# A change to a kernel

A Trainium2 kernel in raw Bass. Each change is traced through the code before it is run; then its result is given, and at the end why.

## The inputs

From the reference program:

~~~python
D_MODEL = 1024
BATCH = 1
SEQ = 512
DEPTH = 2
GRID_W = 64
CTX_LEN = 256
N_BRANCH = 4
BRANCH_W = D_MODEL // 2
GDN_HEADS = 4
GDN_DK = BRANCH_W // GDN_HEADS
GDN_DV = BRANCH_W // GDN_HEADS
GDN_CONV = 4
GDN_CHUNK = 64
HY_W = BRANCH_W
HY_ORDER = 2
HY_CONV = 3
HY_EMB = 33
HY_BANDS = (HY_EMB - 1) // 2
HY_FH = 64
HY_DECAY_TARGET = 1e-2
HY_FAST_PCT = 0.3
HY_SLOW_PCT = 1.5
HY_MIN_DECAY = math.log(HY_DECAY_TARGET) / HY_SLOW_PCT
HY_MAX_DECAY = math.log(HY_DECAY_TARGET) / HY_FAST_PCT
GQA_HEADS = 4
GQA_KV = 2
GQA_HD = BRANCH_W // GQA_HEADS
DIFF_HEADS = 4
DIFF_HD = BRANCH_W // DIFF_HEADS
DIFF_QK = DIFF_HD // 2
Q_BLOCK = 128
ROPE_THETA = 10000.0
EPS = 1e-6
ALPHA = (2.0 * DEPTH) ** 0.25
BETA = (8.0 * DEPTH) ** -0.25
N_IN = (3 * GDN_HEADS * GDN_DK + 4 * GDN_HEADS + BRANCH_W + 4 * HY_W + 2 * GQA_HEADS * GQA_HD + 2 * GQA_KV * GQA_HD
        + 4 * DIFF_HEADS * DIFF_QK + DIFF_HEADS * DIFF_HD + BRANCH_W + N_BRANCH * D_MODEL)
F32 = jnp.float32
~~~

The reference program's inputs, by name, type and shape:

~~~text
x: float32 [1, 512, 1024]
c: float32 [1, 1024]
ctx: float32 [1, 256, 1024]
c_ctx: float32 [1024]
w_ada: float32 [2, 1024, 3072]
b_ada: float32 [2, 3072]
w_in: float32 [2, 1024, 11792]
gdn_conv: float32 [2, 4, 1536]
gdn_a_log: float32 [2, 2, 4]
gdn_dt_bias: float32 [2, 2, 4]
gdn_norm: float32 [2, 128]
hy_conv: float32 [2, 3, 1536]
hy_w1: float32 [2, 33, 64]
hy_b1: float32 [2, 64]
hy_w2: float32 [2, 64, 64]
hy_b2: float32 [2, 64]
hy_w3: float32 [2, 64, 64]
hy_b3: float32 [2, 64]
hy_w4: float32 [2, 64, 2048]
hy_freq: float32 [2, 64]
hy_bias: float32 [2, 2, 512]
gqa_qn: float32 [2, 128]
gqa_kn: float32 [2, 128]
diff_lam: float32 [2, 4, 64]
diff_norm: float32 [2, 128]
w_br: float32 [2, 4, 512, 1024]
w_out: float32 [2, 1024, 1024]
ln_g: float32 [2, 1024]
ln_b: float32 [2, 1024]
~~~

## The kernel

This version passes the check below. Parts that the changes do not touch are left out, as marked.

~~~python
import math
from contextlib import ExitStack
import numpy as np
import concourse.bass as bass
from concourse import mybir
D = 1024
LAT, CTX = 512, 256
TOK = LAT + CTX
DEPTH = 2
BW = D // 2
HEADS, HD = 4, 128
KV = 2
# ... lines 13 to 17 left out
P = 128
KT = D // P
LT, CT = LAT // P, CTX // P
NT = LT + CT
# ... lines 22 to 24 left out
LEVELS = 7
# ... lines 26 to 34 left out
C_ID, C_LE, C_GT, C_GE, C_LT, C_ONE, C_SWAP, C_EPS = range(8)
# ... lines 36 to 262 left out
FILTER_LOADS = 2 + LT * LT + 2 * CT
HELD = 5
OUT_AT = CONV_OF[STREAM.index((DEPTH - 1, "out", 0, 0))]
CLASS = 4
# ... lines 267 to 274 left out
class Lane:
    def __init__(self, eng, sems):
        self.eng, self.sems = eng, sems
        self.made, self.due, self.pieces, self.owner = {}, {}, 0, {}
    def done(self, ins, name):
        ins.then_inc(self.sems[name], 1)
        self.made[name] = self.made.get(name, 0) + 1
    def own(self, name):
        self.eng.wait_ge(self.sems[name], self.made[name])
    def step(self, ins, name):
        self.done(ins, name)
        self.own(name)
    def take(self, name, n=1):
        self.due[name] = self.due.get(name, 0) + n
        self.eng.wait_ge(self.sems[name], self.due[name])
# ... lines 290 to 298 left out
def trunk(nc, A, out):
    es = ExitStack()
    with es:
        def sb(name, shape, dt=f32, stack=es):
            return stack.enter_context(nc.sbuf_tensor("t_" + name, shape, dt))
        names = ("stream_used", "w_hi", "w_ready", "fence_pe", "fence_act", "fence_dve", "act_step", "dve_step",
                 "ada_silu", "ada_row", "ada_t", "ada_mod",
                 "f_mlp", "f_arg", "f_sin", "f_h4", "f_sd", "f_w4", "f_fo", "f_oc", "f_ev", "f_stage",
                 "ln_var", "ln_sd", "ln_n", "ln_x", "ln_t", "ln_u", "ln_split",
# ... lines 308 to 314 stand in the diff
                 "mg_sil", "mg_y", "mg_sg", "mg_br", "mg_acc", "gl_mm", "gl_ev",
                 "hy_z1", "hy_tr", "hy_z", "hy_oc", "hy_ps", "hy_h", "hy_y", "hy_iv", "hy_inv",
                 "at_xw", "at_sq", "at_sw", "at_sum", "at_rs", "at_qk", "at_vc", "at_vt", "at_vtok",
# ... lines 318 to 321 left out
        sems = {n: es.enter_context(nc.semaphore(n)) for n in names}
# ... lines 323 to 330 left out
        ps = es.enter_context(nc.psum_tensor("ps", [P, 8, 512], f32))
# ... lines 332 to 357 left out
        with ExitStack() as m:
            mask_f = sb("mask_f", [P, 2 * LEVELS * P], stack=m)
        whi, wlo = sb("whi", [P, CONV, 1024], f32r), sb("wlo", [P, CONV, 1024], f32r)
        cst = sb("cst", [P, 8, P])
        masks = sb("masks", [P, 2, LEVELS - 1, 64], u8)
# ... lines 363 to 372 left out
        ident, ones, swap = cst[:, C_ID, :], cst[:, C_ONE, :], cst[:, C_SWAP, :]
        eps = cst[:, C_EPS, 0:1]
        eps128 = cst[:, C_EPS, 1:2]
        ident64 = cst[:, C_EPS, 64:P]
        near = slice(0, 64), slice(64, P)
# ... lines 378 to 384 left out
        w4 = net[:, 5 * TOK + 256:5 * TOK + 256 + 2048]
        abT = oT_flat[0:16, 2048:2048 + TOK]
# ... lines 387 to 392 stand in the diff
            mrow = sb("mrow", [2, 2, 512], stack=m)
            bada = sb("bada", [2, 2, 512], stack=m)
# ... lines 395 to 406 left out
        with ExitStack() as m:
            qT, kT = sb("g_qT", [P, HEADS, TOK], stack=m), sb("g_kT", [P, HEADS, TOK], stack=m)
            gtok = sb("gtok", [P, NT, BW], stack=m)
# ... lines 410 to 412 left out
            ec = sb("ec", [P, 5, NT * 8], stack=m)
            gsc = sb("gsc", [P, 4, NT * 8], stack=m)
            ssq = sb("ssq", [P, 4, NT * HEADS], stack=m)
# ... lines 416 to 421 left out
            with ExitStack() as m2:
                grp = sb("grp", [P, 2, 7, BW], stack=m2)
        ktok = acc[:, 0:NT * BW].rearrange("p (i w) -> p i w", i=NT)
        vtok = acc[:, NT * BW:2 * NT * BW].rearrange("p (i w) -> p i w", i=NT)
# ... lines 426 to 440 left out
        with ExitStack() as m:
            aq = sb("aq", [P, HEADS, TOK], stack=m)
            ak = sb("ak", [P, HEADS, TOK], stack=m)
# ... lines 444 to 448 left out
            asc = sb("asc", [P, 2, NT * HEADS], stack=m)
# ... lines 450 to 539 left out
        def chunk(t, d):
            return ((4, 5, 0, 1, 2, 3), (5, 4, 3, 2, 1, 0))[d][t]
# ... lines 542 to 549 left out
        def by_head(x):
            return x.rearrange("p (h c) -> p h c", h=HEADS)
        def over_heads(m):
            return m.unsqueeze(1).broadcast_to([m.shape[0], HEADS, m.shape[1]])
# ... lines 554 to 576 left out
        def _(sp):
# ... lines 578 to 780 left out
            sp.wait_ge(sems["st_h"], 16 * (NT + LT + 1))
# ... lines 782 to 799 left out
        def _(pe):
            ln = Lane(pe, sems)
            at, nslot, spectra, freed, owner = [0], [0], [0], {}, {}
            def claim(*banks):
                for b in banks:
                    if b in owner:
                        name, n = owner.pop(b)
                        pe.wait_ge(sems[name], n)
            def lend(name, *banks):
                freed[name] = freed.get(name, 0) + 1
                for b in banks:
                    owner[b] = (name, freed[name])
# ... lines 812 to 824 left out
            def heads(bank, lhs, rhs):
                for h in range(HEADS):
                    c = slice(h * P, (h + 1) * P)
                    last = pe.matmul(ps[:, bank, c], lhs(h, c), rhs(h, c), start=True, stop=True)
                return last
# ... lines 830 to 836 left out
            def blocks(bank, lhs, rhs, apart=None, whole=False, lv=LEVELS):
                if lv <= IN_DVE:
                    return small_blocks(bank, lhs, rhs, whole)
                for h in range(HEADS):
                    c = slice(h * 64, h * 64 + 64)
                    for k in range(2) if apart is None else (apart,):
                        m = k if apart is None else 1 - k
                        a = slice(h * P + near[m].start, h * P + near[m].stop) if whole else c
                        last = pe.matmul(ps[near[m], bank, c], lhs[near[k], a], rhs[near[k], c], start=True, stop=True)
                return last
            def turn(bank, src):
                for h in range(HEADS):
                    last = pe.transpose(ps[:, bank, h * P:(h + 1) * P], src[:, h * P:(h + 1) * P], ident)
                return last
# ... lines 851 to 915 left out
            def open_layer(l):
                g = groups(l)
                def taps(x, t):
                    st, t0, nt, o = g[x]
# ... lines 920 to 927 left out
                for kind, a, b in opening(l):
# ... lines 929 to 957 left out
                    if kind == "blk":
                        st, t0, nt, o = g[a]
# ... lines 960 to 1006 left out
            def half(nt, r, w, z_of, name):
                nb = nt // 2
# ... lines 1009 to 1014 left out
            def gdn_project(l, gates):
# ... lines 1016 to 1028 left out
                for j in range(12):
# ... lines 1030 to 1032 left out
                    if j == 0:
                        pe.wait_ge(sems["ab_w"], l + 1)
                        claim(6, 7)
                        for a, b in segs(True):
                            for k in range(KT):
                                c = slice(k * 16, (k + 1) * 16)
# ... lines 1039 to 1042 left out
                    if j == 1:
                        pe.wait_ge(sems["ab_f"], l + 1)
                        claim(7)
                        for t in range(NT):
                            last = pe.transpose(ps[:, 7, t * 16:(t + 1) * 16], abT[:, t * P:(t + 1) * P],
                                                cst[0:16, C_ID, 0:16])
                        ln.done(last, "ab_t")
                        lend("ab_act", 7)
                    if j == 6:
                        pe.wait_ge(sems["ab_g"], l + 1)
                        claim(5)
                        for x, c in enumerate((C_LE, C_GT, C_GE, C_LT, C_ONE)):
                            last = pe.matmul(ps[:, 5, 48 * x:48 * x + 48], cst[:, c, :], gs[:, 9, :], start=True, stop=True)
# ... lines 1056 to 1061 left out
                for h in range(HEADS):
                    spread(lambda t: ktok[:, t, h * P:(h + 1) * P], NT, 1 + h % 3, "k_t", "k_t_ok")
                ln.take("k_t_ok", HEADS)
            def gdn_scan(l):
                freed["g_s"] = freed.get("g_s", 0) + 1
                def decays(t):
# ... lines 1068 to 1075 stand in the diff
                        tok = slice(chunk(t, d) * P, (chunk(t, d) + 1) * P)
# ... lines 1077 to 1105 stand in the diff
                    for lv in range(1, LEVELS):
                        for d in range(2 if lv > 1 else 0):
# ... lines 1108 to 1114 stand in the diff
                        if lv == 4 and t + 1 < NT:
                            k_by_k(t + 1)
                        if lv == LEVELS - 1:
                            for d in range(2):
                                tok = slice(cc[d] * P, (cc[d] + 1) * P)
                                pe.wait_ge(sems["g_s"], 11 * l + 1 + (2 * (t - 1) + d + 1 if t else 0))
                                claim(3 * d + 2)
# ... lines 1122 to 1129 stand in the diff
                            ln.take("g_q_ok")
                            ln.take("g_y")
                            if lv < LEVELS - 1:
                                claim(B + 2)
                                ln.done(blocks(B + 2, grp[:, d, 3, 256:512], grp[:, d, 5, :], lv=lv), "g_p")
                                lend("g_x", B + 2)
                            if lv <= IN_DVE:
                                lend("g_y")
                                continue
                            claim(B + 1)
                            ln.done(blocks(B + 1, grp[:, d, 5, :], grp[:, d, 3, 256:512],
                                           1 - d if lv == LEVELS - 1 else None), "g_pt")
                            lend("g_y", B + 1)
                        if lv == 1:
                            for d in range(2):
                                if d and t and (l == 0 or chunk(t - 1, 1) < LT):
                                    within_chunk(1)
# ... lines 1147 to 1162 stand in the diff
                    for d in range(2):
                        B = 3 * d
                        ln.take("g_y")
                        ln.take("g_yf")
                        ln.take("g_r")
                        claim(B + 2)
                        ln.done(heads(B + 2, lambda h, c: grp[:, d, 4, c], lambda h, c: grp[:, d, 0, c]), "g_vn")
                        lend("g_vn_ok", B + 2)
                    yield
                    for d in range(2):
                        B, tok = 3 * d, slice(cc[d] * P, (cc[d] + 1) * P)
                        if outs[d]:
                            claim(B)
# ... lines 1176 to 1182 stand in the diff
                            ln.take("g_ktail")
                            claim(3 * d + 2)
                            ln.done(heads(3 * d + 2, lambda h, c: ktail[:, d, c], lambda h, c: grp[:, d, 0, c]), "g_su")
                            lend("g_s", 3 * d + 2)
                    for d in range(2):
                        if outs[d] and (d == 0 or t + 1 == NT):
                            within_chunk(d)
                    yield
            def out_norm(l, tok):
                ln.take("on_x", tiles(l == 0))
                for h in range(HEADS):
                    spread(lambda t: tok[:, t, h * P:(h + 1) * P], tiles(l == 0), 2 + h % 2, "on_t", "on_ok")
# ... lines 1195 to 1214 left out
            def hyena(l):
                full = l == 0
                def to_tok(o, j, conv, i=2):
# ... lines 1218 to 1221 left out
                    spread(lambda t: tokens_of(hcv[:, j % 2, :], 0, LT, t) if t < LT else
                           tokens_of(hcv[:, j % 2, :], LAT, CT, t - LT), tiles(full), i, "hy_tr", "hy_z")
# ... lines 1224 to 1465 left out
        def _(act):
            ln = Lane(act, sems)
            nslot, stage, high, units, odd, used = [0], [0], [0], [0], [0], [0]
            def split_next():
# ... lines 1470 to 1473 left out
                act.activation(conv_slot(c)[0], raw[:, s % RAW, :], ACT.Copy).then_inc(sems["w_hi"], 1)
# ... lines 1475 to 1531 left out
            def run(o, i, f, **kw):
                return act.activation(o, i, f, **kw)
# ... lines 1534 to 1547 left out
            def open_layer(l):
                if l == 0:
                    act.wait_ge(sems["ld_c"], 16)
                    ln.done(run(cs[:, :, :], craw[:, :, :], ACT.Silu), "ada_silu")
                    act.dma_start(cst[:, 0:1, :], A["cst"][:, 0:1, :]).then_inc(sems["ld_const"], 16)
                    act.dma_start(sel[:, :, :], A["sel"]).then_inc(sems["ld_const"], 16)
                    act.wait_ge(sems["ld_par"], 96)
                for kind, a, b in opening(l):
                    if kind == "net":
# ... lines 1557 to 1565 left out
                        if a == 2 and l == 0:
                            act.dma_start(cst[:, 1:8, :], A["cst"][:, 1:8, :]).then_inc(sems["ld_c"], 16)
# ... lines 1568 to 1571 left out
                            act.dma_start(mask_f[:, :], A["masks"]).then_inc(sems["ld_h"], 16)
# ... lines 1573 to 1575 left out
                    if kind == "blk":
                        st, t0, nt, o = groups(l)[a]
# ... lines 1578 to 1591 left out
                    if kind == "put":
                        st, t0, nt, o = groups(l)[a]
# ... lines 1594 to 1626 left out
            def gdn_project(l, evacs):
                def tok(j):
                    if j < 4:
                        return
                    h, dst = j % 4, ktok if j < 8 else vtok
                    ln.take("kv_t")
                    ln.done(run(dst[:, :, h * P:(h + 1) * P],
                                slot(2 + j % 2)[:, 0:TOK].rearrange("p (t c) -> p t c", t=NT), ACT.Copy), "kv_tok")
                for j in range(12):
# ... lines 1636 to 1638 left out
                    ln.done(run(folded(gcv[:, j % 2, 0:w], full), next_wide(full), ACT.Copy,
                                scale=par[:, 4 * j + 1:4 * j + 2]), "cv_tap")
                    ln.take("cv_done")
                    if j < 4:
                        ln.step(run(qT[:, j, 0:w], gcv[:, j % 2, 0:w], ACT.Silu), "act_step")
                        ln.lag("q_sum", 2)
                        ln.done(run(gsq[:, j % 2, 0:w], qT[:, j, 0:w], ACT.Square), "q_sq")
                    else:
                        ln.done(run(gsl[:, j % 2, :], gcv[:, j % 2, :], ACT.Silu), "cv_silu")
                    tok(j - 1)
                    if j == 2:
# ... lines 1650 to 1652 left out
                        ln.done(run(gsc[:, 0, :].rearrange("p (t c) -> p t c", t=NT), ab[:, :, 8:16], ACT.Sigmoid),
                                "ab_act")
                    if j == 6:
                        act.wait_ge(sems["cum_ps"], l + 1)
                        ln.done(run(ec[:, :, :], ps[:, 5, 0:240].rearrange("p (x c) -> p x c", x=5), ACT.Exp),
                                "cum_exp")
                    if j == 10:
                        act.wait_ge(sems["k_sum"], l + 1)
                        run(ssq[:, 2, :], ssq[:, 0, :], ACT.Sqrt, scale=float(HD), bias=eps128)
                        ln.done(run(ssq[:, 3, :], ssq[:, 1, :], ACT.Sqrt, bias=eps), "k_sd")
                for _ in range(2):
                    next(evacs)
                tok(11)
                for h in range(HEADS):
                    ln.take("k_t")
                    ln.done(run(kT[:, h, :], slot(1 + h % 3)[:, 0:TOK], ACT.Copy), "k_t_ok")
                run(bst[:, 0, 0, 0:1], eps, ACT.Exp)
            def gdn_scan(l):
                def decays():
# ... lines 1672 to 1681 stand in the diff
                        r = near[1 - d] if lv == LEVELS - 1 else slice(0, P)
                        ln.done(run(grp[r, d, 5, 0:256], ps[r, 3 * d + 1, 0:256], ACT.Copy), "g_q_ok")
                        if lv == LEVELS - 1:
                            act.wait_ge(sems["g_y"], 2 * LEVELS * (NT * l + t) + 2 * LEVELS - 3 + d)
# ... lines 1686 to 1732 stand in the diff
                        ln.done(run(grp[:, d, 0, :], ps[:, 3 * d + 2, :], ACT.Copy), "g_vn_ok")
                    yield
                    if t + 1 < NT:
                        q_of(t + 1, 1)
                    yield
            def out_norm(l, ss, w, evacs, staged):
                n = HEADS * tiles(l == 0)
                for _ in segs(l == 0):
                    next(evacs)
                ln.take("on_ss")
                ln.done(run(ss[:, 1, 0:n], ss[:, 0, 0:n], ACT.Sqrt, scale=1.0 / HD, bias=eps), "on_sd")
                for _ in evacs:
                    last = "the tiles behind the last round"
                for h in range(HEADS):
                    if staged and h == 1:
                        for i in range(2):
                            act.wait_ge(gl_st[i], 16 * ((units[0] + 1 - i) // 2))
                    ln.take("on_t")
                    ln.done(run(oT[:, h, 0:width(l == 0)], slot(2 + h % 2)[:, 0:width(l == 0)], ACT.Copy, scale=w),
                            "on_ok")
# ... lines 1753 to 1771 left out
            def conv_tap(l, ftile, j, last=False):
# ... lines 1773 to 1779 left out
                ln.done(run(folded(hcv[:, j % 2, 0:w], l == 0), s, ACT.Copy, scale=par[:, c:c + 1]), "cv_tap")
            def hyena(l):
                w = width(l == 0)
                def tok(j, i=2):
                    nt = tiles(l == 0)
                    ln.take("hy_tr")
                    ln.done(run(z[:, 0:nt, j * P:(j + 1) * P],
                                slot(i)[:, 0:w].rearrange("p (t c) -> p t c", t=nt), ACT.Copy), "hy_z")
                def results(st, j):
                    t0, nt, parts = (LT, CT, 2) if st else (0, LT, CLASS)
                    o0 = inverse_at(st, j)
                    ln.done(run(oT[:, j, t0 * P:(t0 + nt) * P].rearrange("p (s r) -> p r s", r=parts),
                                ps_flat[:, o0:o0 + nt * P].rearrange("p (r s) -> p r s", r=parts), ACT.Copy), "hy_inv")
# ... lines 1793 to 1982 left out
        def _(dve):
# ... lines 1984 to 1990 left out
            def tt(o, a, b, op):
                return dve.tensor_tensor(o, a, b, op)
            def ts(o, a, s1, s2, op0, op1=None):
                if op1 is None:
                    return dve.tensor_scalar(o, a, s1, None, op0)
                return dve.tensor_scalar(o, a, s1, s2, op0, op1)
            def stt(o, a, s, b, op0, op1):
                return dve.scalar_tensor_tensor(out=o, in0=a, scalar=s, in1=b, op0=op0, op1=op1)
            def step(ins):
                ln.step(ins, "dve_step")
# ... lines 2001 to 2074 left out
            def open_layer(l):
                g = groups(l)
                dve.wait_ge(sems["ld_par"], 256 if l else 96)
                def taps(x, t):
                    st, t0, nt, o = g[x]
# ... lines 2080 to 2092 left out
                for kind, a, b in opening(l):
# ... lines 2094 to 2113 left out
                    if kind == "blk":
                        st, nt, n = g[a][0], g[a][2], stage[0]
# ... lines 2116 to 2157 left out
            def conv(i, cv, full, taps, c0, signal):
                ln.take("cv_tap")
                for x in range(taps):
# ... lines 2161 to 2163 left out
                    for e, lo, hi, a, b in shifted(full, x - 1):
                        ins = stt(cv[:, a:b], ps[:, 2 * i + e, lo:hi], w, cv[:, a:b], ALU.mult, ALU.add)
                    ln.step(ins, signal if x == taps - 1 else "dve_step")
            def gdn_project(l):
                full = l == 0
                dve.wait_ge(sems["ld_part"], 16 * (4 * l + 1))
                step(dve.memset(ssq[:, 0, :], 1.0))
                split(wab[:, :], wab_hi[:, :], wab_lo[:, :], "ab_w")
                def late(j):
                    if j < 4:
                        ln.take("q_sum")
                        t = tiles(full)
                        dst = ssq[:, 0, :].rearrange("p (t h) -> p t h", h=HEADS)[:, 0:t, j]
                        ln.done(dve.tensor_copy(dst, ps[:, 4 + 2 * (j % 2), 0:t]), "q_sum_ok")
                kh = ktok.rearrange("p i (h d) -> p (i h) d", h=HEADS)
                g = [gs[:, i, :] for i in range(10)]
                def dirs(x, d):
                    return x.rearrange("p (t d h) -> p t d h", t=NT, d=2)[:, :, d, :]
                def log_decay_argument():
# ... lines 2183 to 2187 left out
                    step(ts(g[1], g[0], -1.0, None, ALU.mult))
                    step(ts(g[3], g[0], 0.0, None, ALU.max))
                    ln.done(tt(g[2], g[0], g[1], ALU.max), "ab_z")
                def log_decay():
                    dve.wait_ge(sems["ab_act"], l + 1)
                    step(ts(g[5], g[4], 2.0, None, ALU.add))
                    step(dve.reciprocal(g[5], g[5]))
                    step(tt(g[6], g[4], g[5], ALU.mult))
                    step(tt(g[7], g[6], g[6], ALU.mult))
                    step(ts(g[9], g[7], 1.0 / 19, 1.0 / 17, ALU.mult, ALU.add))
                    for c in range(7, -1, -1):
                        step(tt(g[9], g[9], g[7], ALU.mult))
                        step(ts(g[9], g[9], 1.0 / (2 * c + 1), None, ALU.add))
                    step(tt(g[9], g[9], g[6], ALU.mult))
                    step(stt(g[9], g[9], 2.0, g[3], ALU.mult, ALU.add))
                    ea = gs[:, 8, 0:8].unsqueeze(1).broadcast_to([P, NT, 8])
                    g9 = g[9].rearrange("p (t c) -> p t c", t=NT)
                    step(tt(g9, g9, ea, ALU.mult))
                    ln.done(ts(g[9], g[9], -1.0, None, ALU.mult), "ab_g")
                for j in range(12):
# ... lines 2208 to 2218 left out
                    if j == 9:
                        ln.take("kv_tok", 4)
                        step(tt(gtok[:, :, :], ktok, ktok, ALU.mult))
                        sq = gtok[:, :, :].rearrange("p i (h d) -> p (i h) d", h=HEADS)
                        ln.step(dve.tensor_reduce(ssq[:, 1, :], sq, AX.X, ALU.add), "k_sum")
                    if j == 10:
# ... lines 2225 to 2231 stand in the diff
                        step(dve.reciprocal(ssq[:, 2:4, :], ssq[:, 2:4, :]))
# ... lines 2233 to 2241 stand in the diff
                    c = chunk(t, d)
# ... lines 2243 to 2249 stand in the diff
                        last = f(h, slice(h * P, (h + 1) * P))
                    return last
                def m_of(t):
                    for d in range(2):
# ... lines 2254 to 2280 stand in the diff
                    if l == 0 or c < LT:
                        ln.take("g_oa")
                        ln.step(tt(gtok[:, c, :], ps[:, 6, :], gtok[:, c, :], ALU.add), "g_o2")
                for d in range(2):
                    log_decays(0, d)
                fence(ln, "dve")
# ... lines 2287 to 2295 stand in the diff
                    for lv in range(1, LEVELS):
                        for d in range(2):
                            B = 3 * d
                            x, y = by_head(grp[:, d, 3, 0:256]), by_head(grp[:, d, 3, 256:512])
                            if lv < LEVELS - 1:
                                ln.take("g_p")
                                ln.step(dve.copy_predicated(x, over_heads(masks[:, d, lv, :]),
                                                            by_head(ps[:, B + 2, 0:256])), "g_x")
                            if lv <= IN_DVE:
                                ln.step(dve.transpose(grp[:, d, 3, 256:512], grp[:, d, 3, 0:256]), "g_y")
                                continue
                            ln.take("g_pt")
                            if lv == LEVELS - 1:
                                ln.step(dve.tensor_copy(by_head(grp[:, d, 4, :])[near[d], :, near[1 - d]],
                                                        by_head(ps[near[d], B + 1, 0:256])), "g_y")
                                continue
                            ln.step(dve.copy_predicated(y, over_heads(masks[:, 1 - d, lv, :]),
                                                        by_head(ps[:, B + 1, 0:256])), "g_y")
                        if lv == 2 and t:
                            within_chunk(t - 1, 1)
                        if lv == 1:
                            for d in range(2):
                                if d and t and (l == 0 or chunk(t - 1, 1) < LT):
                                    dve.wait_ge(sems["g_oa"], ln.due["g_oa"] + 1)
# ... lines 2320 to 2330 stand in the diff
                        if lv == 4 and t + 1 < NT:
                            m_of(t + 1)
                        if lv == LEVELS - 2:
                            for d in range(2):
# ... lines 2335 to 2351 stand in the diff
                            ln.take("g_su")
                            ln.step(each(lambda h, s: stt(state[:, d, s], state[:, d, s],
                                                          ec[:, 4, i0 + h:i0 + h + 1], ps[:, 3 * d + 2, s],
                                                          ALU.mult, ALU.add)), "g_s")
                    for d in range(2):
                        between_chunks(t, d)
# ... lines 2358 to 2374 stand in the diff
                    ln.done(tt(x, x, r, ALU.mult), "on_x")
            def merge(l, first, last=False):
# ... lines 2377 to 2389 left out
                for p in range(4):
                    ln.take("mg_sg", 2)
                    for dd in range(2):
# ... lines 2393 to 2400 left out
                        else:
                            step(tt(folded(yv[:, 0:w], full), s, gate, ALU.mult))
                            ln.step(tt(acc_f[:, k, 0:w], acc_f[:, k, 0:w], yv[:, 0:w], ALU.add), "mg_acc")
                            if last and k < EARLY:
                                split(acc_f[:, k, 0:w], *mixed(k, slice(0, w)), "wo_in")
            def hyena(l):
                full = l == 0
                w = width(full)
                def low(at):
                    c = CHAIN_LOW.get(at)
                    if c is None:
# ... lines 2412 to 2497 left out
            def attend(l, diff):
# ... lines 2499 to 2513 left out
                for j in range(nqk):
# ... lines 2515 to 2519 left out
                    tmp = atok[:, 0, :]
# ... lines 2521 to 2596 left out
                ln.own("at_o")
            def project_out(l):
                full = l == 0
                w = width(full)
                for k in range(EARLY, KT):
                    if full:
                        split(acc_f[:, k, 0:w], *mixed(k, slice(0, w)), "wo_in")
                        continue
                    ln.take("wo_x")
                    hi, lo = mixed(k, slice(0, w))
                    ln.done(tt(lo, acc_f[:, k, 0:w], hi.bitcast(f32), ALU.subtract), "wo_in")
                ln.own("wo_in")
                if l + 1 < DEPTH:
                    dve.wait_ge(sems["ld_par"], 256)
                for kind, a, b in projecting(l):
# ... lines 2612 to 2626 left out
                    if kind == "evac":
# ... lines 2628 to 2631 left out
                        if b:
                            ln.own("wo_t")
# ... lines 2634 to 2639 left out
                        gained(a)
            for l in range(DEPTH):
                open_layer(l)
# ... lines 2643 to 2649 stand in the diff
                hyena(l)
                fence(ln, "dve")
                merge(l, False)
# ... lines 2653 to 2658 left out
                out_norm(l, atok, ass, prob[:, 0, 0:BW])
# ... lines 2660 to 2663 left out
def shape_tables():
# ... lines 2665 to 2668 left out
    cst = np.zeros((P, 8, P), f)
    cst[:, C_ID], cst[:, C_LE], cst[:, C_GT], cst[:, C_GE], cst[:, C_LT] = eye, m <= j, m > j, m >= j, m < j
    cst[:, C_ONE] = 1.0
    for i in range(0, P, 2):
        cst[i + 1, C_SWAP, i] = -1.0
        cst[i, C_SWAP, i + 1] = 1.0
    cst[:, C_EPS, 0] = EPS
    cst[:, C_EPS, 1] = EPS * HD
    t["cst"] = cst
    masks = np.zeros((P, 2, LEVELS, P), f)
    for lv in range(LEVELS):
        b = 1 << lv
        low = (m // (2 * b) == j // (2 * b)) & ((m // b) % 2 == 1) & ((j // b) % 2 == 0)
        masks[:, 0, lv], masks[:, 1, lv] = low, low.T
    t["masks"] = masks.reshape(P, -1)
# ... lines 2684 to 2766 left out
~~~

## The check

Each version is built for the chip and then run in the instruction-level simulator with its race detector on. The run must end, and the outputs must be finite and agree with the reference within bounds. A version can fail by a data race, a semaphore race, a deadlock, NaN or inf, wrong values, a read of memory that it has not written, or a refusal by the build. The simulator fills memory that was never written with NaN and refuses most reads of bytes that still belong to an earlier tile.

## Change 1, to the kernel above

~~~diff
--- before.py
+++ after.py
@@ -308,7 +308,7 @@
                  "cv_tap", "cv_done", "cv_silu", "q_sq", "q_sum", "q_sum_ok", "kv_t", "kv_tok",
                  "k_sum", "k_sd", "k_norm", "k_t", "k_t_ok", "ab_w", "ab_ps", "ab_f", "ab_t", "ab_z", "ab_act", "ab_g",
                  "cum_ps", "cum_exp",
-                 "g_gm", "g_d", "g_ed", "g_kk", "g_qk", "g_m", "g_a", "g_mt", "g_at", "g_mt_ok", "g_at_ok", "g_x0",
+                 "g_gm", "g_d", "g_ed", "g_kk", "g_qk", "g_m", "g_a", "g_x0",
                  "g_q", "g_q_ok", "g_p", "g_pt", "g_x", "g_y", "g_yf", "g_ktail", "g_ks", "g_r", "g_vn", "g_vn_ok", "g_pre",
                  "g_oi", "g_oa", "g_o1", "g_o2", "g_su", "g_s",
                  "on_ss", "on_sd", "on_x", "on_t", "on_ok",
@@ -387,6 +387,8 @@
         m_buf = oT_flat[:, 0:2 * BW].rearrange("p (d w) -> p d w", d=2)
         g_gst = oT_flat[:, 2 * BW:4 * BW].rearrange("p (d w) -> p d w", d=2)
         ktail = oT_flat[:, 4 * BW:6 * BW].rearrange("p (d w) -> p d w", d=2)
+        def from_row(t, d):
+            return grp[:, d, 2, :] if t % 2 else m_buf[:, d, :]
         with ExitStack() as m:
             sd = sb("sd", [P, 2, 2, 4, BW], stack=m)
             sd_ctx = sb("sd_ctx", [P, 2, 2, 2, BW], stack=m)
@@ -1068,8 +1070,8 @@
                     for d in range(2):
                         ln.take("g_gm")
                         claim(3 * d)
-                        ln.done(pe.matmul(ps[:, 3 * d, :], cst[:, C_GE if d else C_LE, :], m_buf[:, d, :],
-                                          start=True, stop=True), "g_d")
+                        upto = cst[:, C_GE if d else C_LE, :]
+                        ln.done(heads(3 * d, lambda h, c: from_row(t, d)[:, c], lambda h, c: upto), "g_d")
                         lend("g_ed", 3 * d)
                 def k_by_k(t):
                     for d in range(2):
@@ -1077,29 +1079,22 @@
                         claim(3 * d)
                         ln.done(heads(3 * d, lambda h, c: kT[:, h, tok], lambda h, c: kT[:, h, tok]), "g_kk")
                         lend("g_m", 3 * d)
-                def turn_m():
+                def first_q(t):
                     for d in range(2):
                         ln.take("g_m")
-                        claim(3 * d)
-                        ln.done(turn(3 * d, m_buf[:, d, :]), "g_mt")
-                        lend("g_mt_ok", 3 * d)
-                def first_q():
-                    for d in range(2):
-                        ln.take("g_mt_ok")
                         ln.take("g_x0")
                         claim(3 * d + 1)
-                        ln.done(blocks(3 * d + 1, grp[:, d, 2, :], grp[:, d, 3, :], None, True, 1), "g_q")
+                        ln.done(blocks(3 * d + 1, from_row(t, d), grp[:, d, 3, :], None, True, 1), "g_q")
                         lend("g_q_ok", 3 * d + 1)
                         lend("g_y")
                 def within_chunk(d):
-                    ln.take("g_at_ok")
+                    ln.take("g_a")
                     claim(6)
                     ln.done(heads(6, lambda h, c: grp[:, d, 6, c], lambda h, c: grp[:, d, 0, c]), "g_oa")
                     lend("g_o2", 6)
                 decays(0)
                 k_by_k(0)
-                turn_m()
-                first_q()
+                first_q(0)
                 for t in range(NT):
                     cc = [chunk(t, d) for d in range(2)]
                     outs = [l == 0 or c < LT for c in cc]
@@ -1108,7 +1103,7 @@
                             B = 3 * d
                             ln.take("g_x")
                             claim(B + 1)
-                            ln.done(blocks(B + 1, grp[:, d, 2, :], grp[:, d, 3, :], d if lv == LEVELS - 1 else None, True,
+                            ln.done(blocks(B + 1, from_row(t, d), grp[:, d, 3, :], d if lv == LEVELS - 1 else None, True,
                                            lv),
                                     "g_q")
                             lend("g_q_ok", B + 1)
@@ -1122,8 +1117,6 @@
                                 ln.done(heads(3 * d + 2, lambda h, c: kT[:, h, tok], lambda h, c: state[:, d, c]),
                                         "g_ks")
                                 lend("g_r", 3 * d + 2)
-                            if t + 1 < NT:
-                                turn_m()
                         yield
                         for d in range(2):
                             B = 3 * d
@@ -1147,16 +1140,9 @@
                                 if outs[d]:
                                     B, tok = 3 * d, slice(cc[d] * P, (cc[d] + 1) * P)
                                     claim(B)
-                                    ln.done(heads(B, lambda h, c: qT[:, h, tok], lambda h, c: kT[:, h, tok]),
+                                    ln.done(heads(B, lambda h, c: kT[:, h, tok], lambda h, c: qT[:, h, tok]),
                                             "g_qk")
                                     lend("g_a", B)
-                        if lv == 2:
-                            for d in range(2):
-                                if outs[d]:
-                                    ln.take("g_a")
-                                    claim(3 * d)
-                                    ln.done(turn(3 * d, grp[:, d, 0, :]), "g_at")
-                                    lend("g_at_ok", 3 * d)
                         if lv == 3 and t + 1 < NT:
                             decays(t + 1)
                         yield
@@ -1176,7 +1162,7 @@
                             ln.done(heads(B, lambda h, c: qT[:, h, tok], lambda h, c: state[:, d, c]), "g_oi")
                             lend("g_o1", B)
                     if t + 1 < NT:
-                        first_q()
+                        first_q(t + 1)
                     for d in range(2):
                         ln.take("g_vn_ok")
                         if t + 1 < NT:
@@ -1672,10 +1658,6 @@
                     for d in range(2):
                         ln.take("g_d")
                         ln.done(run(grp[:, d, 1, :], ps[:, 3 * d, :], ACT.Exp), "g_ed")
-                def turned_m():
-                    for d in range(2):
-                        ln.take("g_mt")
-                        ln.done(run(grp[:, d, 2, :], ps[:, 3 * d, :], ACT.Copy), "g_mt_ok")
                 def q_of(t, lv):
                     for d in range(2):
                         ln.take("g_q")
@@ -1686,47 +1668,34 @@
                             for r in near:
                                 last = run(by_head(grp[:, d, 4, :])[r, :, r], by_head(grp[r, d, 3, 256:512]), ACT.Copy)
                             ln.done(last, "g_yf")
-                def identities():
+                def identities(t):
                     for d in range(2):
-                        ln.done(run(by_head(grp[:, d, 3, 0:256]), over_heads(ident64), ACT.Copy), "g_pre")
+                        if t:
+                            act.wait_ge(sems["g_pt"], 4 * (NT * l + t - 1) + 3 + d)
+                        ln.done(run(by_head(grp[:, d, 3, 256:512]), over_heads(ident64), ACT.Copy), "g_pre")
                 def by_rows(dst, src, scale, name):
                     for h in range(HEADS):
                         last = run(dst[:, h * P:(h + 1) * P], src[:, h * P:(h + 1) * P], ACT.Copy, scale=scale(h))
                     ln.done(last, name)
-                def beta_v(t):
-                    for d in range(2):
-                        c = chunk(t, d)
-                        by_rows(grp[:, d, 0, :], vtok[:, c, :],
-                                lambda h: gsc[:, 0, c * 8 + d * 4 + h:c * 8 + d * 4 + h + 1], "g_pre")
                 def k_tail(t):
                     for d in range(2):
                         c = chunk(t, d)
                         by_rows(ktail[:, d, :], ktok[:, c, :],
-                                lambda h: ec[:, 2 * d + 1, c * 8 + d * 4 + h:c * 8 + d * 4 + h + 1], "g_ktail")
-                identities()
+                                lambda h: gsc[:, 2, c * 8 + d * 4 + h:c * 8 + d * 4 + h + 1], "g_ktail")
+                identities(0)
                 decays()
-                turned_m()
                 q_of(0, 1)
                 for t in range(NT):
-                    outs = [l == 0 or chunk(t, d) < LT for d in range(2)]
                     for lv in range(1, LEVELS):
                         if lv > 1:
                             q_of(t, lv)
-                        if lv == 3:
-                            beta_v(t)
                         if lv == 4 and t + 1 < NT:
                             k_tail(t)
                         yield
-                        if lv == 2:
-                            for d in range(2):
-                                if outs[d]:
-                                    ln.take("g_at")
-                                    ln.done(run(grp[:, d, 6, :], ps[:, 3 * d, :], ACT.Copy), "g_at_ok")
                         if lv == 3 and t + 1 < NT:
                             decays()
                         if lv == LEVELS - 1 and t + 1 < NT:
-                            turned_m()
-                            identities()
+                            identities(t + 1)
                         yield
                     for d in range(2):
                         ln.take("g_vn")
@@ -2225,7 +2194,8 @@
                         step(ts(gsc[:, 1, :], gsc[:, 0, :], -1.0, None, ALU.mult))
                         dve.wait_ge(sems["cum_exp"], l + 1)
                         for d in range(2):
-                            step(tt(dirs(gsc[:, 3, :], d), dirs(ec[:, 2 * d, :], d), dirs(gsc[:, 1, :], d), ALU.mult))
+                            step(ts(dirs(gsc[:, 3, :], d), dirs(ec[:, 2 * d, :], d), -1.0, None, ALU.mult))
+                            step(tt(dirs(gsc[:, 2, :], d), dirs(ec[:, 2 * d + 1, :], d), dirs(gsc[:, 0, :], d), ALU.mult))
                         ln.step(dve.memset(state[:, :, :], 0.0), "g_s")
                     if j == 11:
                         dve.wait_ge(sems["k_sd"], l + 1)
@@ -2233,9 +2203,6 @@
                         ln.done(tt(kh, kh, ssq[:, 3, :].unsqueeze(2).broadcast_to([P, NT * HEADS, P]), ALU.mult),
                                 "k_norm")
                 ln.due["kv_tok"] += 4
-                for d in range(2):
-                    rq = ssq[:, 2, :].rearrange("p (t h) -> p t h", t=NT)
-                    step(tt(dirs(gsc[:, 2, :], d), dirs(ec[:, 2 * d, :], d), rq, ALU.mult))
             def gdn_scan(l):
                 g9 = gs[:, 9, :]
                 def log_decays(t, d):
@@ -2243,7 +2210,7 @@
                     m = cst[:, C_LT if d else C_GT, :]
                     for h in range(HEADS):
                         i = c * 8 + d * 4 + h
-                        last = ts(m_buf[:, d, h * P:(h + 1) * P], m, g9[:, i:i + 1], None, ALU.mult)
+                        last = ts(from_row(t, d)[:, h * P:(h + 1) * P], m, g9[:, i:i + 1], None, ALU.mult)
                     ln.done(last, "g_gm")
                 def each(f):
                     for h in range(HEADS):
@@ -2254,27 +2221,28 @@
                         i0 = chunk(t, d) * 8 + d * 4
                         ln.take("g_ed")
                         ln.take("g_kk")
-                        ln.step(each(lambda h, s: stt(m_buf[:, d, s], ps[:, 3 * d, s],
+                        ln.step(each(lambda h, s: stt(from_row(t, d)[:, s], ps[:, 3 * d, s],
                                                       gsc[:, 1, i0 + h:i0 + h + 1], grp[:, d, 1, s],
                                                       ALU.mult, ALU.mult)), "g_m")
+                def first_y(t, d):
+                    ln.take("g_pre")
+                    y = by_head(grp[:, d, 3, 256:512])
+                    for r in near:
+                        last = dve.copy_predicated(y[r], over_heads(masks[r, 1 - d, 0, :]),
+                                                   by_head(from_row(t, d))[r, :, r])
+                    ln.step(last, "g_y")
                 def first_x(d):
-                    ln.take("g_pre")
-                    x = by_head(grp[:, d, 3, 0:256])
-                    for r in near:
-                        last = dve.copy_predicated(x[r], over_heads(masks[r, d, 0, :]), by_head(m_buf[:, d, :])[r, :, r])
-                    ln.step(last, "g_x0")
-                def first_y(d):
-                    ln.done(dve.transpose(grp[:, d, 3, 256:512], grp[:, d, 3, 0:256]), "g_y")
+                    ln.done(dve.transpose(grp[:, d, 3, 0:256], grp[:, d, 3, 256:512]), "g_x0")
                 def between_chunks(t, d):
                     c = chunk(t, d)
                     i0 = c * 8 + d * 4
                     if l == 0 or c < LT:
                         ln.take("g_oi")
                         if c in [chunk(x, e) for x in range(t) for e in range(2)] + [chunk(t, 0)] * d:
-                            ln.step(each(lambda h, s: stt(gtok[:, c, s], ps[:, 3 * d, s], gsc[:, 2, i0 + h:i0 + h + 1],
+                            ln.step(each(lambda h, s: stt(gtok[:, c, s], ps[:, 3 * d, s], ec[:, 2 * d, i0 + h:i0 + h + 1],
                                                           gtok[:, c, s], ALU.mult, ALU.add)), "g_o1")
                         else:
-                            ln.step(each(lambda h, s: ts(gtok[:, c, s], ps[:, 3 * d, s], gsc[:, 2, i0 + h:i0 + h + 1],
+                            ln.step(each(lambda h, s: ts(gtok[:, c, s], ps[:, 3 * d, s], ec[:, 2 * d, i0 + h:i0 + h + 1],
                                                          None, ALU.mult)), "g_o1")
                 def within_chunk(t, d):
                     c = chunk(t, d)
@@ -2287,9 +2255,9 @@
                 step(dve.memset(grp[:, :, 4, :], 0.0))
                 m_of(0)
                 for d in range(2):
+                    first_y(0, d)
+                for d in range(2):
                     first_x(d)
-                for d in range(2):
-                    first_y(d)
                 for t in range(NT):
                     cc = [chunk(t, d) for d in range(2)]
                     outs = [l == 0 or c < LT for c in cc]
@@ -2320,11 +2288,12 @@
                                 if outs[d]:
                                     B, c = 3 * d, cc[d]
                                     ln.take("g_qk")
-                                    step(each(lambda h, s: stt(grp[:, d, 0, s], ps[:, B, s],
-                                                               ssq[:, 2, c * HEADS + h:c * HEADS + h + 1],
+                                    i0 = c * 8 + d * 4
+                                    step(each(lambda h, s: stt(grp[:, d, 6, s], ps[:, B, s],
+                                                               gsc[:, 0, i0 + h:i0 + h + 1],
                                                                grp[:, d, 1, s], ALU.mult, ALU.mult)))
-                                    a = by_head(grp[:, d, 0, :])
-                                    ln.done(tt(a, a, over_heads(cst[:, C_LE if d else C_GE, :]), ALU.mult), "g_a")
+                                    a = by_head(grp[:, d, 6, :])
+                                    ln.done(tt(a, a, over_heads(cst[:, C_GE if d else C_LE, :]), ALU.mult), "g_a")
                         if lv == 2 and t + 1 < NT:
                             for d in range(2):
                                 log_decays(t + 1, d)
@@ -2335,17 +2304,14 @@
                                 c = cc[d]
                                 i0 = c * 8 + d * 4
                                 ln.take("g_ks")
-                                ln.take("g_pre")
                                 ln.done(each(lambda h, s: stt(grp[:, d, 0, s], ps[:, 3 * d + 2, s],
-                                                              gsc[:, 3, i0 + h:i0 + h + 1], grp[:, d, 0, s],
+                                                              gsc[:, 3, i0 + h:i0 + h + 1], vtok[:, c, s],
                                                               ALU.mult, ALU.add)), "g_r")
                     if t + 1 < NT:
                         for d in range(2):
+                            first_y(t + 1, d)
+                        for d in range(2):
                             first_x(d)
-                    for d in range(2):
-                        ln.take("g_vn")
-                        if t + 1 < NT:
-                            first_y(d)
                     if t + 1 < NT:
                         for d in range(2):
                             i0 = cc[d] * 8 + d * 4
@@ -2358,17 +2324,23 @@
                         if d == 0 or t + 1 == NT:
                             within_chunk(t, d)
                 ln.skip(scan_tiles(l))
-            def out_norm(l, tok, ss, tmp):
+            def out_norm(l, tok, ss, tmp, rq=None):
                 nt = tiles(l == 0)
+                n = slice(0, nt * HEADS)
                 for i in range(nt):
                     step(tt(tmp, tok[:, i, :], tok[:, i, :], ALU.mult))
                     ins = dve.tensor_reduce(ss[:, 0, i * HEADS:(i + 1) * HEADS], by_head(tmp), AX.X, ALU.add)
-                    if i == nt - 1:
+                    if i == nt - 1 and rq is None:
                         ln.done(ins, "on_ss")
                     else:
                         step(ins)
+                if rq is not None:
+                    step(tt(ss[:, 0, n], ss[:, 0, n], rq[:, n], ALU.mult))
+                    ln.done(tt(ss[:, 0, n], ss[:, 0, n], rq[:, n], ALU.mult), "on_ss")
                 ln.take("on_sd")
-                step(dve.reciprocal(ss[:, 1, 0:nt * HEADS], ss[:, 1, 0:nt * HEADS]))
+                step(dve.reciprocal(ss[:, 1, n], ss[:, 1, n]))
+                if rq is not None:
+                    step(tt(ss[:, 1, n], ss[:, 1, n], rq[:, n], ALU.mult))
                 for i in range(nt):
                     x = by_head(tok[:, i, :])
                     r = ss[:, 1, i * HEADS:(i + 1) * HEADS].unsqueeze(2).broadcast_to([P, HEADS, P])
@@ -2643,7 +2615,7 @@
                 fence(ln, "dve")
                 gdn_project(l)
                 gdn_scan(l)
-                out_norm(l, gtok, ssq, grp[:, 0, 0, :])
+                out_norm(l, gtok, ssq, grp[:, 0, 0, :], ssq[:, 2, :])
                 fence(ln, "dve")
                 merge(l, True)
                 fence(ln, "dve")
~~~

### Trace

1. The diff in order.
 - Names: "g_mt", "g_at", "g_mt_ok", "g_at_ok" go.
 - `from_row(t, d)`: `grp[:, d, 2, :]` for odd t, `m_buf[:, d, :]` for even t.
 - PE `decays`: operands swapped, bank 3d, "g_d". `turn_m` and the "g_at" transpose go. `first_q` takes "g_m". `within_chunk` takes "g_a". kT and qT swap in "g_qk".
 - ACT: `turned_m`, `beta_v` and the grp 6 copy go. `identities` writes the y half `grp[:, d, 3, 256:512]` behind a "g_pt" wait. `k_tail` scales by `gsc[:, 2]`.
 - DVE: `gsc` rows 2 and 3 are redefined; `first_y` precedes `first_x`; the attention matrix goes to grp 6; "g_r" adds `vtok`; the "g_vn" take goes; `out_norm` gets `rq`.

2. Algebra of `decays`. `log_decays` for d=0 stores (k > col) * g[k]. With lhs = `from_row` and rhs = `C_LE`, ps[p,f] = sum of g[k] over p < k <= f: the transpose of the old decay, upper triangular. `k_by_k` is symmetric, so `m_of` leaves M transposed, scaled by -beta of the partition, the source token. That is the column-scaled form: T' = (I + L diag(b))^-1, and diag(b) T' equals the old T diag(b). The right side must then be v - e*kS, and beta must move into its consumers. "g_r" uses `gsc[:, 3]` = -ec with unscaled `vtok`; the attention uses `gsc[:, 0]` per partition; `k_tail` uses ec * beta. All three agree.

3. Orientation. `first_q` and the level blocks used `grp 2` as lhs, which was the transpose of m; `from_row` is now that transpose directly. `first_y` masks with `1 - d`, upper for d=0, and `first_x` transposes into x. The DVE transpose works on 32x32 blocks; level 0 plus the identity is nonzero only in 2x2 diagonal blocks, so that is exact. At level 6 `apart=d` with d=0 reads rows 0:64, columns 64:128, the filled half.

4. Attention. `heads(B, kT, qT)` gives ps[j,i]; the mask `C_GE if d else C_LE` keeps j <= i for d=0. As lhs, grp 6 must hold A transposed, which it does. The q norm is left out and must return in `out_norm`: the squares are multiplied by rq twice, and the reciprocal deviation by rq once. Row 2 of `ssq` keeps the reciprocal from j == 11; `out_norm` overwrites rows 0 and 1 only. `n` is 24 wide for l=0, 16 for l=1, in (t h) order. Each product is behind a `step`.

5. Does the "g_pt" count fit? `IN_DVE` is not printed, but the DVE transposes 32x32 blocks, and level lv fills blocks of 2^(lv+1); 4 is the last level that fits. With 4, "g_pt" comes from levels 5 and 6: four per t, in order lv5 d0, d1, lv6 d0, d1. `identities(t+1)` waits for 4*(NT*l + t) + 3 + d: for t=0, l=0 that is 3 and 4, the level 6 matmuls; for t=4, 19 and 20; for l=1, first trip, 27 and 28. Level 6 "g_pt" is the last PE read of y. ACT's own last read of y, the `grp 4` copy in `q_of(t, 6)`, stands earlier on the same FIFO engine. DVE's last y write, level 5, precedes PE's "g_y" take number 11 + d. The overwrite is closed.

6. "g_y" counts. DVE emits two from `first_y` and two per level: 14 per t, as `2 * LEVELS` expects. PE lends two in `first_q` and twelve in the levels, in the same order. The order on DVE stays lv6, then `first_y(t+1)`, 13, 14, 15, 16.

7. `first_x` overwrites x at once, without "g_vn". Last reader: PE "g_q" at level 6, before that level's "g_pt", which DVE took. The Trainium skill states that matmuls start and complete in program order. `first_x` reads y after the own-wait of `first_y`'s `ln.step`. The next writer of x, `copy_predicated` at level 1, takes "g_p", behind PE's "g_x0" take.

8. `from_row` alternation. `log_decays(t+1)` writes at lv 2 of t into the buffer used at t-1; PE's last read there, lv 6 of t-1, precedes a "g_pt" DVE took. At t=0 `m_buf` is written before `fence(ln, "dve")`, as earlier; `grp 2` is first written after it. NT=6 starts layer 1 on `m_buf` again. `m_of(t+1)` overwrites after "g_ed", hence after "g_d". PE reads it after its two "g_m" takes in `first_q`.

9. grp 6 now has DVE as writer. For d=0, DVE took "g_oa" of t-1 at the end of t-1. For d=1, the printed `dve.wait_ge(sems["g_oa"], ln.due["g_oa"] + 1)` guards it, and PE's `within_chunk(1)` comes before its "g_qk" for d=1. "g_a" takes run (t,0), (t,1), (t+1,0), matching the increments; for l=1 the first outputs are at t=2 on both sides.

10. grp 1: could ACT's lv 3 `decays` overwrite it under the DVE attention product? PE's `claim(3 * d)` finds owner "g_a" and waits, then "g_d" releases ACT. Where no output exists, nothing reads it at lv 1. The bank sequence is g_qk/g_a, g_d/g_ed, g_kk/g_m, g_oi/g_o1, each claim with an owner.

11. grp 0: DVE writes "g_r" at lv 5. Earlier readers "g_su" and "g_oa" of t-1 were taken by DVE at the end of t-1 and at lv 2. ACT's "g_vn_ok" write precedes "g_su". `grp 4` at the next lv 6 is also behind "g_su", so the dropped "g_vn" take leaves nothing open.

12. `vtok` on DVE: `ln.due["kv_tok"] += 4` skips a wait. Who orders ACT's writes? They precede ACT's "g_ed", taken in `m_of(0)`; ScalarE is strict FIFO per the Trainium skill. `gsc[:, 2]` on ACT: written at j == 10 with own-waits, then "g_gm", PE, "g_d", ACT. Closed.

13. Deadlock: `first_y(t+1)` needs `identities(t+1)`, which needs level 6 "g_pt", which needs only level 5 and 6 work. PE's `first_q(t+1)` needs "g_x0"; nothing before that waits for "g_vn_ok". "g_pre" is two per t on both sides. No cycle.

14. Operands: `copy_predicated` and `transpose` keep their earlier shapes and SBUF or PSUM places; no space grows. ACT's fence before `identities(0)` and the body of `small_blocks` are left out.

15. Forecast: a pass. The riskiest new access is ACT's write of the y half under PE's level 6 read, closed by `act.wait_ge(sems["g_pt"], 4 * (NT * l + t - 1) + 3 + d)`.

Verdict before the run: it passes the check (chance of passing: 86 in 100).

### Result

The version failed with a data race.

~~~text
RaceCondition: Single-core race (core 0)
WRITE(t_grp) without proper synchronization with prior op READ(t_grp) which is Activation instruction #175, but this WRITE is only synchronized with Activation instructions through #174.
Prior Instruction I-20440 : ACT Activation wait:S[g_y]>=11 out=[dt.float32@t_grp_set+2048:[[7168, 64], [128, 4], [1, 64]]] in=[dt.float32@t_grp_set+1792:[[7168, 64], [1, 256]], 0, 1, 0] func=ActivationFunctionType.Copy 
Current Instruction I-20448 : ACT Activation wait:S[g_pt]>=3 out=[dt.float32@t_grp_set+1792:[[7168, 128], [1, 256]]] in=[dt.float32@t_cst_set+960:[[1024, 128], [0, 4], [1, 64]], 0, 1, 0] func=ActivationFunctionType.Copy  update:S[g_pre]++1
~~~

## Trying a fix

The message sets ACT's write I-20448, the first `identities(1)` copy into `grp[:, 0, 3, 256:512]` behind "g_pt" >= 3, against ACT's read I-20440, number 175, the first `grp 4` copy in `q_of(0, 6)` behind "g_y" >= 11. PE issues its third "g_pt" after taking the "g_q_ok" of the instruction before, number 174, so that wait proves nothing about 175. The two `near` copies end in "g_yf", which PE takes only later, before "g_vn". The change moved `identities` from the x half onto the y half, which ACT itself reads; issue order on one engine was taken for completion. A repair can make ACT wait for both sides' own "g_yf" before the overwrite. `identities` is the place, since only this write needs it.

~~~diff
--- before.py
+++ after.py
@@ -1672,4 +1672,5 @@
                     for d in range(2):
                         if t:
+                            ln.own("g_yf")
                             act.wait_ge(sems["g_pt"], 4 * (NT * l + t - 1) + 3 + d)
                         ln.done(run(by_head(grp[:, d, 3, 256:512]), over_heads(ident64), ACT.Copy), "g_pre")
~~~

`ln.own("g_yf")` waits for every "g_yf" ACT has issued, including both copies for each d of level 6, so the y half is free of ACT's reads. Those copies need only "g_y" 11 and 12, so no cycle arises, and no count changes. PE's reads stay behind "g_pt"; the numbers 174 and 3 confirm its count. The remaining risk is a fault later in the scan that this early stop hid. Chance of passing: 87 in 100.

The patched version passed the check.

The pass confirms that waiting for "g_yf" closes the reported pair and that no later fault was hidden; the patched version was not run on a chip. The patch cures the fault for the check. It orders slightly more than it must: the cause's "both sides' own" is more than d=0's write needs, which is d=0's "g_yf"; `ln.own` also waits for d=1's copies there, and the second call repeats the same count. No other place needs mending.

## Why change 1 failed

The rule comes from the message: a later write on the same engine, here ACT, needs a wait or an explicit drain that covers the earlier read. Before the change the dropped DVE take of "g_vn" protected the y half, since `first_y` was its next writer and ACT's `identities` wrote only 0:256.

For a chip, the Trainium skill calls the ScalarE queue strict FIFO and puts overlap of adjacent ACTIVATEs at about 93 ns, out of at least 186 ns each; four activations lie between the reported pair, and one between d=1's last copy and d=1's write. Its measured same-engine hazard is read after write.

On a chip. Only the checker objects to this; by the code and the pages no harm to the result on a chip follows (not run).

The trace in hindsight. Step 5 reached the exact pair and dismissed it: "stands earlier on the same FIFO engine". It did not ask which semaphore covers the copy. The kernel's own `ln.step(run(qT[:, j, 0:w], ...), "act_step")` shows that ACT waits for itself before a dependent access.

Step 11 judged the dropped `ln.take("g_vn")` for grp 0 and grp 4, and step 7 for x; neither asked what the take had done for the y half. What they concluded holds: the take would delay DVE's `first_y`, but not the ACT write that comes before it.

Step 12 also cites strict FIFO, but there DVE waits on "g_ed", which an ACT instruction after the `vtok` writes raises, and the message's "through #174" counts such a wait as covering every earlier activation. The failing and the patched version read `vtok` alike, and the passing run reported nothing there. The "g_pt" and "g_y" counts of steps 5 and 6 hold.

To carry over. When a change moves a write of a buffer onto an engine that also reads it, find a semaphore raised by that read, or by a later compute instruction of the same engine, and check that the writer's wait implies it, or that an explicit drain stands between the two; a wait fed by an earlier instruction of that engine, or queue order, does not satisfy this checker.
